# A change to a kernel

A Trainium2 kernel in raw Bass. Each change is traced through the code before it is run; then its result is given, and at the end why.

## The inputs

From the reference program:

~~~python
D_MODEL = 1024
BATCH = 1
SEQ = 256
DEPTH = 2
HEAD_DIM = 64
ROPE_THETA = 10000.0
RMS_EPS = 1e-6
QBLK = 128
NEG_INF = -1e30
GRID_W = 64
NA_HEADS = 8
NA_ROWS = 8
NA_COLS = 16
NA_WIDTH = NA_HEADS * HEAD_DIM
MLA_HEADS = 8
MLA_Q_RANK = 256
MLA_KV_RANK = 128
MLA_NOPE = 64
MLA_ROPE = 32
MLA_V = 64
DIL_PAIRS = ((128, 1), (512, 4), (2048, 16))
DIL_GROUPS = len(DIL_PAIRS)
DIL_HEADS = D_MODEL // HEAD_DIM
D_FF = 4 * D_MODEL
N_EVEN = (DEPTH + 1) // 2
N_ODD = DEPTH // 2
EVEN_IN = 3 * NA_WIDTH + MLA_Q_RANK + MLA_KV_RANK + MLA_ROPE
EVEN_MIX = NA_WIDTH + MLA_HEADS * MLA_V
ODD_IN = DIL_GROUPS * 3 * DIL_HEADS * HEAD_DIM
ODD_MIX = DIL_HEADS * HEAD_DIM
N_A = DEPTH // 2
N_B = DEPTH - N_A
MEM_LEN = 256
MEM_HEADS = 4
MEM_HEAD_DIM = D_MODEL // 8
MEM_WIDTH = MEM_HEADS * MEM_HEAD_DIM
CONV_DIM = D_MODEL
CONV_WIDTH = 3
FOX_HEADS = 8
FOX_HEAD_DIM = D_MODEL // FOX_HEADS
FOX_WIDTH = FOX_HEADS * FOX_HEAD_DIM
D_FF_2 = ((8 * D_MODEL // 3 + 255) // 256) * 256
def setup_inputs(seed=0):
    out = dict(first_inputs(seed))
    for name, value in second_inputs(seed + 1).items():
        if name != "x":
            out[name + "_2"] = value
    return out
def setup_inputs(seed=0):
    import zlib
    import numpy as np
    out = dict(_drawn_inputs(seed))
    spreads = {}
    factors = {'ev_q_norm': 3.533,
     'ffn_norm_2': 3.611,
     'mem_norm_2': 8.0,
     'kv_norm_2': 8.0,
     'final_norm_2': 2.714}
    for name, (base, spread) in spreads.items():
        noise = np.random.default_rng([zlib.crc32(name.encode()), seed]).standard_normal(out[name].shape)
        drawn = base * np.exp(spread * noise) if base else spread * noise
        out[name] = __import__('jax').numpy.asarray(drawn.astype(out[name].dtype))
    for name, factor in factors.items():
        out[name] = (out[name] * factor).astype(out[name].dtype)
    return out
~~~

## The kernel

This version passes the check below. Parts that the changes do not touch are left out, as marked.

~~~python
from contextlib import ExitStack
import numpy as np
import concourse.bass as bass
from concourse import mybir
F32 = mybir.dt.float32
F32R = mybir.dt.float32r
ALU = mybir.AluOpType
ACT = mybir.ActivationFunctionType
AXIS = mybir.AxisListType
P = 128
S = 256
TT = S // P
D = 1024
KD = D // P
CH = 2048
TCOLS = CH // KD
EPS = 1e-6
# ... lines 18 to 21 left out
RES = 4
RUN = S // RES
# ... lines 24 to 44 left out
NGAIN = _at
class Count:
    def __init__(self, sem):
        self.sem, self.n, self.dyn = sem, 0, 0
# ... lines 49 to 53 left out
def repeat(engine, n, body, counts=(), straight=False):
# ... lines 55 to 69 left out
    def add(self, kind, name, chunks=0, uses=0, **more):
        st = dict(kind=kind, name=name, g=self.g, u=self.u, n=chunks, down=self.down, **more)
# ... lines 72 to 76 left out
def make_plan(w):
    p = Plan()
    def norm(gain, fill=None, again=False, by_residue=False, rows=True, factor=None, twice=False,
             times=1.0):
        fill = fill and dict(zip(("what", "l", "c"), fill))
# ... lines 82 to 86 left out
    def natural(name, weight, col, blocks, ncols=512, **more):
# ... lines 88 to 110 left out
    done = 0
# ... lines 112 to 152 left out
def build_program(nc, a, out):
# ... lines 154 to 171 left out
    with ctx:
        def sb(name, shape, dt=F32):
            return ctx.enter_context(nc.sbuf_tensor(name, shape, dt))
        def sem(name):
            return ctx.enter_context(nc.semaphore(name))
# ... lines 177 to 179 left out
        XM = sb("XM", [P, KD, 2, S], F32R)
        XN = sb("XN", [P, KD, 2, S], F32R)
        SX = sb("SX", [P, 2, 2, 2 * S], F32R)
        X = sb("X", [P, TT, D])
        K = sb("K", [P, NKEPT])
        G = sb("G", [P, NGAIN])
# ... lines 186 to 188 left out
        ST = sb("ST", [P, 64])
        RR = sb("RR", [P, S])
        U = sb("U", [P, 23040])
        PS = ctx.enter_context(nc.psum_tensor("PS", [P, 8, 512], F32))
# ... lines 193 to 196 left out
        ident = const("ident")
# ... lines 198 to 205 left out
        MEM_S = region(18432, 2 * D).rearrange("p (t n) -> p t n", t=TT)
# ... lines 207 to 214 left out
        RB = dict(mem_k0=8192, mem_k1=9216, mem_v0=10240, mem_v1=11264, fox_k=12288,
                  fox_v=14336, fox_q=16384, ck=18432, sm=20992, pt=22016)
        FBIAS = P + S
# ... lines 218 to 221 left out
        GF = region(RB["pt"], D)
        conv_b = region(RB["fox_k"], 1024).rearrange("p (c n) -> p c n", c=2)
        conv_cu = region(RB["fox_k"] + 1024, 2 * (S + 2)).rearrange("p (f t) -> p f t", f=2)
        conv_acc = region(RB["fox_k"] + 1664, 512).rearrange("p (f t) -> p f t", f=2)
        conv_tap = region(RB["fox_k"] + 2176, 512).rearrange("p (f t) -> p f t", f=2)
        dest_at = dict(R, **{k: RB[k] for k in RB if k not in ("sm", "pt")}, h=H0)
# ... lines 228 to 233 stand in the diff
        raw_tail = sem("raw_tail")
        raw_full = [sem("raw_full0"), sem("raw_full1")]
        w_hi = sem("w_hi")
# ... lines 237 to 243 left out
        x_new = sem("x_new")
        n_sq = sem("n_sq")
        n_rstd = sem("n_rstd")
# ... lines 247 to 251 left out
        n_tr = sem("n_tr")
        n_hi = sem("n_hi")
        n_lo = sem("n_lo")
# ... lines 255 to 264 left out
        xm_done = sem("xm_done")
# ... lines 266 to 284 left out
        out_done = sem("out_done")
# ... lines 286 to 323 left out
        x_count = 0
        for st in stages:
            st["h0"] = h_count
            if st["kind"] == "attend":
# ... lines 328 to 336 left out
                for what, h in st["what"]:
# ... lines 338 to 348 left out
                    if e["parts"] == 2:
                        first = n_groups - e["slot"]
# ... lines 351 to 375 left out
            st["x0"] = x_count
            if st["kind"] in ("down", "final") or st.get("twice"):
                x_count += 4
        stages[0]["led"] = stages[0]["raised"] = False
# ... lines 380 to 385 stand in the diff
        for n, e in enumerate(heads):
            u, i = e["unit"], e["slot"]
            free, taken = e["free"], e["taken"]
            e["o_bank"] = taken if e["G"] == 3 else taken + u % 2
            e["score_banks"] = ((4 + 2 * i, 5 + 2 * i) if e["G"] == 3 else
# ... lines 391 to 428 left out
        for n, st in enumerate(stages):
# ... lines 430 to 470 left out
        tokens_in = lambda st, x: x.rearrange("p (j r) -> p r j", r=RES) if st.get("by_residue") else x
        tokens_out = lambda st, x: x.rearrange("p (r j) -> p r j", r=RES) if st.get("by_residue") else x
        halves = lambda h: slice(h * (CH // 2), (h + 1) * (CH // 2))
        starts = lambda i, s=0: isinstance(i, int) and i == 0 and s == 0
        def after_first(engine, n, body, first=1):
# ... lines 476 to 482 left out
        def _(sp):
            for t in range(TT):
                sp.dma_start(X[:, t, :], a["x"][0, t * P:(t + 1) * P, :]).then_inc(x_in[t], 16)
            def load(g, slot, src, ks, n):
                if not isinstance(g, int) or g >= 2:
                    sp.wait_ge(w_lo, 2 * (g - 1))
                elif g == 1:
                    sp.wait_ge(raw_full[0], 16)
                dst = W_raw[:, slot, 0:ks * n].rearrange("p (k n) -> p k n", k=ks)
                sp.dma_start(dst, src).then_inc(raw_full[slot], 16)
# ... lines 493 to 497 left out
            for st in stages:
# ... lines 499 to 501 left out
                if st["name"] == "norm_mlp0":
                    sp.dma_start(K[:, FIRST:], a["const"][:, FIRST:NKEPT]).then_inc(consts_in, 16)
# ... lines 504 to 527 left out
                elif kind == "dilated_in":
                    def swap_halves(r):
                        sp.wait_ge(acc_read, st["u"] + 10 * (r // 8) + r % 8 + 1)
                        if r >= 2:
                            sp.wait_ge(rope_kept, r - 1)
# ... lines 533 to 555 left out
                elif kind == "down":
                    ks = st["ks"]
                    def body(i):
                        for s in range(2):
                            load(g0 + 2 * i + s, slots[s],
                                 w_[:, bass.ds((2 * i + s) * ks, ks), :], ks, st["ncols"])
                    repeat(sp, n // 2, body)
# ... lines 563 to 572 stand in the diff
            def chunk_ready(g, h=1):
                pe.wait_ge(w_lo, 2 * g + h + 1)
            def acc_free(u):
                if not isinstance(u, int) or u >= 2:
                    pe.wait_ge(acc_read, u - 1)
            def wT(tile, slot, k, fb):
                return tile[:, slot, k * TCOLS + fb * P:k * TCOLS + (fb + 1) * P]
            both_halves = lambda xn, k: xn[:, k, :, :].rearrange("p a t -> p (a t)")
            def up_chunk(g, u, slot, pair, xn=XN, first=True, between=None,
# ... lines 582 to 588 stand in the diff
                    if between and (fb, k) == at:
# ... lines 590 to 597 stand in the diff
                        mm(bank[:, S:], wT(W_lo, slot, k, fb), xn[:, k, 0, :],
                           start=False, stop=False)
                    else:
                        mm(bank[:, S:], wT(W_lo, slot, k, fb), xn[:, k, 0, :],
# ... lines 602 to 609 left out
            def natural_chunk(g, slot, pair, c, ncols, between={}):
                for t in range(TT):
                    if t in between:
                        between[t]()
                    for ks in range(4):
# ... lines 615 to 622 stand in the diff
                last.then_inc(chunk_done, 1)
            def fill_chunk(st, between=None):
                g, u = st["g"], st["u"]
                if st["fill"]["what"] == "k":
                    up_chunk(g, u, g % 2, u % 2, XM, between=between, at=(0, 3))
# ... lines 628 to 634 stand in the diff
                            between()
                        n = slice(k * TCOLS, (k + 1) * TCOLS)
                        last = three(PS[:, 2 * (u % 2) + t, 0:TCOLS],
                                     XM[:, k, 0, t * P:(t + 1) * P], XM[:, k, 1, t * P:(t + 1) * P],
                                     W_hi[:, g % 2, n], W_lo[:, g % 2, n], k == 0, k == KD - 1)
                last.then_inc(chunk_done, 1)
            def down_chunk(st, g, staged, slot, first, final, tiles=range(TT), last_half=True):
# ... lines 642 to 645 left out
                for t in tiles:
                    steps = [(ks, b) for ks in range(ks_n) for b in range(2)]
                    order = sorted(steps, key=lambda x: x[1]) if final else steps
                    for at, (ks, b) in enumerate(order):
# ... lines 650 to 654 left out
                        last = three(PS[:, 4 + 2 * t + b, 0:hi - lo],
                                     SX[:, slot, 0, x], SX[:, slot, 1, x],
                                     W_hi[:, slot, n], W_lo[:, slot, n],
                                     first and ks == 0, final and ks == ks_n - 1)
                        if final and ks == ks_n - 1 and (t, b) != (1, 1):
                            last.then_inc(tile_done, 1)
                if last_half:
                    last.then_inc(chunk_done, 1)
# ... lines 663 to 685 stand in the diff
                last.then_inc(r_rows, 1)
            runs = [(t, g, half) for t in range(TT) for g in (1, 2) for half in range(2)]
            def scores(u):
# ... lines 689 to 747 left out
            def open_attention(st):
# ... lines 749 to 751 left out
                if st["name"] == "even":
                    pe.wait_ge(x_new, uq["x0"] + 4)
                for u in st["units"][:opened(st)]:
                    scores(u)
            def turn_sums():
                pe.wait_ge(f_sum, 1)
                for q in range(TT):
                    last = mm(PS[:, 4, q * 8:q * 8 + 8], f_cum[:, q * P:(q + 1) * P], ident[0:8, 0:8],
                              start=True, stop=True)
                last.then_inc(f_turn, 1)
# ... lines 762 to 768 stand in the diff
                        at = (h % 2) * S + t * P
                        last = tr(PS[0:96, bank + h // 2, at:at + P],
                                  region(src + t * 768 + h * 96, 96), ident)
# ... lines 772 to 779 left out
            for st in stages:
                g0, u0, n, kind = st["g"], st["u"], st["n"], st["kind"]
                slots, pairs = (g0 % 2, (g0 + 1) % 2), (u0 % 2, (u0 + 1) % 2)
                if kind == "norm":
# ... lines 784 to 800 stand in the diff
                    turn_memory(st["blocks"])
                elif kind in ("up", "glu"):
                    def body(i, ss=(0, 1)):
                        for s in ss:
# ... lines 805 to 810 left out
                            up_chunk(g0 + 2 * i + s, u0 + 2 * i + s, slots[s], pairs[s],
                                     first=s == 0 and (starts(i) or not st["raised"]),
# ... lines 813 to 859 left out
                elif kind == "forget":
                    chunk_ready(g0)
                    acc_free(u0)
                    bank = PS[0:8, 2 * pairs[0], :]
# ... lines 864 to 983 left out
        def _(act):
            A = nc.scalar.activation
            def split_hi(g, slot, hs=(0, 1)):
# ... lines 987 to 989 left out
                for h in hs:
                    A(W_hi[:, slot, halves(h)], W_raw[:, slot, halves(h)],
                      ACT.Copy).then_inc(w_hi, 1)
# ... lines 993 to 995 left out
            def cross(g, u, pair, times=1.0):
# ... lines 997 to 999 left out
                A(T0[:, pair, :].rearrange("p (f t) -> p f t", f=2),
                  PS[:, 2 * pair:2 * pair + 2, S:2 * S], ACT.Copy, scale=times).then_inc(cross_out, 1)
            def square(st, t, again=0):
                if st["kind"] == "mem_scale":
                    act.wait_ge(mem_in, 16)
                elif st["x0"] == 0:
                    act.wait_ge(x_in[t], 16)
                src, junk = (MEM, MEM_S) if st["kind"] == "mem_scale" else (X, XS)
                for b in range(2):
                    n = slice(b * 512, b * 512 + 512)
                    if st["kind"] != "mem_scale" and st["x0"]:
                        act.wait_ge(x_new, st["x0"] + 4 * again - 3 + 2 * t + b)
                    if st["i"] + again:
                        act.wait_ge(n_rstd, 2 * (st["i"] + again))
                    A(junk[:, t, n], src[:, t, n], ACT.Square, scale=D ** -0.5,
                      accum_out=ST[:, 2 * t + b:2 * t + b + 1]).then_inc(n_sq, 1)
# ... lines 1016 to 1029 stand in the diff
            def stage_hi(st, j, g, slot, early=False):
                if st["src"] == "c":
                    act.wait_ge(h_done, st["h0"])
                elif st["each"]:
# ... lines 1034 to 1045 left out
                A(SX[:, slot, 0, 0:st["ks"] * S], down_src(st, j), ACT.Copy).then_inc(st_hi, 1)
# ... lines 1047 to 1054 left out
            def keep_pt(n, parts=None):
                e = heads[n]
                for g in range(e["parts"]) if parts is None else parts:
# ... lines 1058 to 1060 left out
                    dst, src = (e["ptile"][0], e["pt"][0]) if g == 0 else e["narrow"]
                    A(dst, src, ACT.Copy).then_inc(s_pte, 1)
            act.dma_start(K[:, 0:FIRST], a["const"][:, 0:FIRST]).then_inc(first_in, 16)
            act.dma_start(G[:], a["gains"]).then_inc(first_in, 16)
# ... lines 1065 to 1067 left out
            for st in stages:
                g0, u0, n, kind = st["g"], st["u"], st["n"], st["kind"]
                slots, pairs = (g0 % 2, (g0 + 1) % 2), (u0 % 2, (u0 + 1) % 2)
                if kind == "final":
                    for t in range(TT):
                        square(st, t)
                elif kind == "norm":
                    if g0 and not st["again"]:
# ... lines 1076 to 1090 stand in the diff
                    if not st["again"]:
                        square(st, 1)
                    if st["lone"] and g0:
                        split_hi(g0 + 1, slots[1], (1,))
                    if st["fill"] and st["fill"]["what"] == "k":
                        cross(g0, u0, pairs[0])
                elif kind == "fill":
                    ahead(g0, slots[0])
                    for t in range(TT):
                        square(st["norm"], t, 1)
                    cross(g0, u0, pairs[0])
# ... lines 1102 to 1108 stand in the diff
                            if st.get("stages"):
                                stage_early(uq)
                            if early_c:
# ... lines 1112 to 1119 left out
                            if st.get("dest") == "na_v" and s == 1:
                                act.wait_ge(mla_t, 4)
                                A(region(R["mla_qT"], 2048)[0:96, :],
                                  PS[0:96, 4:8, :].rearrange("p b n -> p (b n)"),
                                  ACT.Copy, scale=96 ** -0.5).then_inc(mla_a, 1)
# ... lines 1125 to 1150 left out
                elif kind == "glu":
                    def body(i):
                        for s in range(2):
                            if not (st["led"] and starts(i, s)):
                                ahead(g0 + 2 * i + s, slots[s])
                            if s == 0 and sums_in(st, i):
                                act.wait_ge(f_a, 2)
                                A(f_abs, f_abs, ACT.Ln, bias=1.0).then_inc(f_a, 1)
                            if st.get("sums") and isinstance(i, int) and i + s == 1:
                                A(ST[:, 60 + i:61 + i], G[:, 0:1], ACT.Silu)
                            if s == 1:
# ... lines 1162 to 1165 left out
                                A(T3, T1, ACT.Silu).then_inc(silu_out, 1)
                            cross(g0 + 2 * i + s, u0 + 2 * i + s, pairs[s])
                    if st.get("sums"):
                        act.wait_ge(f_v, 1)
                        A(f_abs, f_abs, ACT.Exp, scale=-1.0).then_inc(f_a, 1)
# ... lines 1171 to 1228 left out
                elif kind == "attend":
# ... lines 1230 to 1237 left out
                    if st["name"] == "even":
                        keep_unit(us[0])
                        act.wait_ge(chunk_done, g0)
                        A(region(R["na_v"] + 512, 512), PS[:, st["taken"] + 1, :], ACT.Copy,
                          scale=rstd_of(1)).then_inc(v_kept, 1)
# ... lines 1243 to 1251 left out
                    elif st["name"] == "dilated":
                        act.wait_ge(chunk_done, g0)
                        for t in (1, 0):
                            A(region(DIL0 + 2 * DIL_SIZE + 4096 + 1024 + t * 512, 512)[0:RUN, :],
                              PS[RUN:P, st["taken"] + t, :], ACT.Copy,
                              scale=rope_rstd(t)[RUN:P, :]).then_inc(v_kept, 1)
# ... lines 1258 to 1283 left out
        def _(dve):
# ... lines 1285 to 1290 left out
            def split_lo(g, slot, hs=(0, 1)):
                for h in hs:
                    dve.wait_ge(w_hi, 2 * g + h + 1)
                    V.tensor_tensor(W_lo[:, slot, halves(h)], W_raw[:, slot, halves(h)],
                                    W_hi[:, slot, halves(h)], ALU.subtract).then_inc(w_lo, 1)
# ... lines 1296 to 1298 left out
            def add_halves(st, dst, u, pair):
                dve.wait_ge(cross_out, u - st["u"] + st["cross0"] + 1)
                if st.get("times"):
                    return V.scalar_tensor_tensor(dst.rearrange("p (f t) -> p f t", f=2),
                                                  PS[:, 2 * pair:2 * pair + 2, 0:S], st["times"],
                                                  T0[:, pair, :].rearrange("p (f t) -> p f t", f=2),
                                                  ALU.mult, ALU.add)
                return V.tensor_tensor(dst.rearrange("p (f t) -> p f t", f=2),
                                       PS[:, 2 * pair:2 * pair + 2, 0:S],
                                       T0[:, pair, :].rearrange("p (f t) -> p f t", f=2), ALU.add)
            def by_rows(dst, n):
# ... lines 1310 to 1324 stand in the diff
                if e["probs_back"] is not None:
                    back = heads[e["probs_back"]]
                    dve.wait_ge(s_pt, back["group"][-1])
                sc = e["scores"].rearrange("p (t n) -> p t n", t=2)
                if e["bias"] is None and e["scale"] == 1.0:
                    V.tensor_reduce(e["mx"], sc, AXIS.X, ALU.max, negate=True).then_inc(s_soft, 1)
                    return
                if e["bias"] is None:
                    link(V.tensor_reduce(e["mx"], sc, AXIS.X, ALU.max, negate=True))
                    V.tensor_scalar(e["mx"], e["mx"], e["scale"], None,
                                    ALU.mult).then_inc(s_soft, 1)
# ... lines 1336 to 1397 left out
            def fox_mask(part):
                dve.wait_ge(ck_in, 32)
                for t, hs in (((0, range(6)), (0, range(6, 8))), ((1, range(3)),), ((1, range(3, 6)),),
                              ((1, range(6, 8)),))[part]:
                    n_keys = P * (t + 1)
                    dst = region(fox_bias_at[hs[0]], len(hs) * FBIAS).rearrange(
# ... lines 1404 to 1409 left out
            def window_bias(hs):
                dve.wait_ge(bias_in[hs[0] // 4], 16)
                rows = len(hs) * SLOTS
                view = region(R["na_bias"] + hs[0] * SLOTS * GRID, rows * GRID).rearrange(
# ... lines 1414 to 1419 stand in the diff
                    for b in range(2):
                        h = slice(b * 512, b * 512 + 512)
                        V.scalar_tensor_tensor(X[:, t, h], X[:, t, h], rstd(t), GF[:, h],
                                               ALU.mult, ALU.mult).then_inc(x_new, 1)
            dve.wait_ge(first_in, 32)
            for st in stages:
                g0, u0, n, kind = st["g"], st["u"], st["n"], st["kind"]
                slots, pairs = (g0 % 2, (g0 + 1) % 2), (u0 % 2, (u0 + 1) % 2)
                if st["raised"]:
                    rows_at = st["n_rows"]
                if kind == "mem_rows":
                    for t in range(TT):
                        dve.wait_ge(n_rstd, 2 * mem_i + t + 1)
                        V.tensor_scalar(MEM_S[:, t, :], MEM[:, t, :], ST[:, 2 * t:2 * t + 1], None,
                                        ALU.mult).then_inc(n_scaled, 1)
                elif kind == "mem_scale":
# ... lines 1436 to 1459 stand in the diff
                        at = RB[f"mem_{f['what']}{f['l']}"]
                        if f["what"] == "k":
                            add_halves(st, region(at + f["c"] * 512, 512), u0, pairs[0]
                                       ).then_inc(acc_read, 1)
                        else:
                            dve.wait_ge(chunk_done, g0 + 1)
                            dst = region(at, 1024).rearrange("p (t n) -> p t n", t=2)
                            V.tensor_copy(dst[:, :, f["c"] * TCOLS:(f["c"] + 1) * TCOLS],
                                          PS[:, 2 * pairs[0]:2 * pairs[0] + 2, 0:TCOLS]
# ... lines 1469 to 1475 stand in the diff
                        dve.wait_ge(fox_bias, 1)
                    def body(i, ss=(0, 1)):
                        for s in ss:
# ... lines 1479 to 1486 left out
                            dst = U[:, bass.ds(at + c * 512, 512)]
                            if st["post"] == "copy":
                                add_halves(st, dst, u0 + c, pairs[s]).then_inc(up_sum, 1)
                                if starts(i, s):
                                    dve.wait_ge(r_kept, rows_at)
                                by_rows(dst, st["sum0"] + c + 1).then_inc(acc_read, 1)
                            else:
                                if starts(i, s):
                                    dve.wait_ge(n_sq, 4 * (st["norm"]["i"] + 1))
                                dve.wait_ge(h_done, st["h0"] + c)
                                add_halves(st, T1, u0 + c, pairs[s]).then_inc(acc_read, 1)
                                dve.wait_ge(acc_read, u0 + c + 1)
                                V.scalar_tensor_tensor(dst, T1, 0.0, T1, ALU.max,
                                                       ALU.mult).then_inc(h_done, 1)
# ... lines 1501 to 1504 left out
                elif kind == "glu":
                    def body(i):
# ... lines 1507 to 1510 left out
                        add_halves(st, T1, u0 + 2 * i, pairs[0]).then_inc(acc_read, 1)
# ... lines 1512 to 1518 left out
                        dve.wait_ge(acc_read, u0 + 2 * i + 1)
                        V.tensor_tensor(T1.rearrange("p (f t) -> p f t", f=2),
                                        T1.rearrange("p (f t) -> p f t", f=2),
                                        RR[:].unsqueeze(1).to_broadcast([P, 2, S]),
                                        ALU.mult).then_inc(gate_scaled, 1)
# ... lines 1524 to 1528 left out
                        add_halves(st, T2, u0 + 2 * i + 1, pairs[1]).then_inc(acc_read, 1)
                        if sums_in(st, i):
                            dve.wait_ge(f_turn, 1)
                            V.tensor_copy(ST[:, 32:48], PS[:, 4, 0:16]).then_inc(f_col, 1)
                        dve.wait_ge(acc_read, u0 + 2 * i + 2)
                        dve.wait_ge(silu_out, st["silu0"] + i + 1)
                        V.tensor_tensor(U[:, bass.ds(H0 + i * 512, 512)], T3, T2,
                                        ALU.mult).then_inc(h_done, 1)
# ... lines 1537 to 1559 left out
                elif kind == "dilated_in":
# ... lines 1561 to 1582 left out
                    for j in range(n):
                        i, c = j // 12, j % 12
                        opens = j >= n - 2 and st["next_attend"]
                        if opens and c == 11:
                            first, second = (units[u] for u in opens["units"][:2])
# ... lines 1588 to 1640 left out
                elif kind == "conv":
                    for c in range(4):
                        for part in range(3):
# ... lines 1644 to 1650 left out
                            dst = (conv_b[:, c % 2, :], T1, T2)[part]
# ... lines 1652 to 1656 left out
                elif kind == "down":
# ... lines 1658 to 1669 left out
                    done = 3 * st["down"]
# ... lines 1671 to 1786 left out
        def _(pool):
# ... lines 1788 to 1795 left out
            def power(cols, done, out=None):
                pool.wait_ge(pool_chain, chain.value())
                return nc.gpsimd.tensor_tensor(cols if out is None else out, cols,
                                               ST[:, 62:62 + cols.shape[1]], ALU.pow).then_inc(done, 1)
            pool.wait_ge(first_in, 32)
            both = slice(GAINS["ffn00"], GAINS["ffn00"] + KD)
            nc.gpsimd.tensor_tensor(G[:, both], G[:, both], G[:, GAINS["final"]:GAINS["final"] + KD],
                                    ALU.mult)
            for st in stages:
                g0, n, kind = st["g"], st["n"], st["kind"]
                def mean(i, t):
                    pool.wait_ge(n_sq, 4 * i + 2 * t + 2)
# ... lines 1808 to 1817 stand in the diff
                        power(ST[:, 2 * t:2 * t + 1], n_rstd, rstd_of(t))
                    done = 2 * st["i"] + 2
                    if st["twice"]:
                        for t in range(TT):
# ... lines 1822 to 1826 left out
                            nc.gpsimd.tensor_tensor(rstd_of(t), rstd_of(t), ST[:, 2 * t:2 * t + 1],
                                                    ALU.mult).then_inc(n_rstd, 1)
                        done += 2
                    if st["factor"]:
                        pool.wait_ge(n_rstd, done)
# ... lines 1832 to 1841 left out
                if kind == "down":
                    def body(i, js=(0, 1)):
                        for s in js:
                            j, slot = 2 * i + s, (g0 + s) % 2
                            pool.wait_ge(st_hi, st["staged0"] + j + 1)
                            nc.gpsimd.tensor_tensor(SX[:, slot, 1, 0:st["ks"] * S], down_src(st, j),
                                                    SX[:, slot, 0, 0:st["ks"] * S],
                                                    ALU.subtract).then_inc(st_lo, 1)
# ... lines 1850 to 1856 left out
                    if st["name"] == "ev_o":
                        pool.wait_ge(x_new, st["x0"] + 4)
# ... lines 1859 to 1861 left out
                    if st["name"] in ("od_o", "b_out"):
                        pool.wait_ge(x_new, st["x0"] + 4)
                        pool.dma_start(GF, wide(gains[st["name"] == "b_out"])).then_inc(gain_in, 16)
                elif st.get("sums"):
# ... lines 1866 to 1872 left out
                    for h in range(8):
                        for t in range(TT):
                            dst = region(fox_bias_at[h] + t * P, P * (t + 1))
# ... lines 1876 to 1878 left out
                elif kind == "conv":
# ... lines 1880 to 1886 left out
                    for c in range(4):
                        if c == 3:
                            for j in range(2):
                                slot = (then["g"] + j) % 2
                                pool.wait_ge(st_hi, then["staged0"] + j + 1)
                                Pg.tensor_tensor(SX[:, slot, 1, :], down_src(then, j), SX[:, slot, 0, :],
                                                 ALU.subtract).then_inc(st_lo, 1)
# ... lines 1894 to 1897 left out
                        for tap in (2, 1, 0):
                            dst = conv_acc if tap == 2 else conv_tap
# ... lines 1900 to 1993 left out
~~~

## The check

Each version is built for the chip and then run in the instruction-level simulator with its race detector on. The run must end, and the outputs must be finite and agree with the reference within bounds. A version can fail by a data race, a semaphore race, a deadlock, NaN or inf, wrong values, a read of memory that it has not written, or a refusal by the build. The simulator fills memory that was never written with NaN and refuses most reads of bytes that still belong to an earlier tile.

## Change 1, to the kernel above

~~~diff
--- before.py
+++ after.py
@@ -228,6 +228,7 @@
         first_in = sem("first_in")
         consts_in = sem("consts_in")
         gain_in = sem("gain_in")
+        n_mean = sem("n_mean")
         x_in = [sem("x_in0"), sem("x_in1")]
         mem_in = sem("mem_in")
         warm = sem("warm")
@@ -380,6 +381,9 @@
         for st, after in zip(stages, stages[1:]):
             st["lone"] = st["kind"] == "norm" and not st["fill"]
             after["led"] = st["lone"]
+            free = 2 * ((st["u"] + 1) % 2)
+            st["groups"] = (([((0,), free), ((1,), free + 1), ((2,), 4), ((3,), 5)] if st["lone"]
+                             else [((0, 1), 4), ((2, 3), 5)]) + [((4, 5), 6), ((6, 7), 7)])
             after["raised"] = (st["kind"] == "norm" and st["rows"] and not st["twice"]
                                and st is not stages[0]) or st["kind"] == "fill" or after.get("latents", False)
         last_score, last_pt = {}, {}
@@ -563,10 +567,13 @@
                     if n % 2:
                         load(g0 + n - 1, (g0 + n - 1) % 2, w_[:, (n - 1) * ks:n * ks, :], ks,
                              st["ncols"])
-            for t in range(TT):
-                sp.wait_ge(x_new, x_count - 4 + 2 * (t + 1))
-                sp.dma_start(out[0, t * P:(t + 1) * P, :], X[:, t, :]).then_inc(out_done, 16)
-            sp.wait_ge(out_done, 16 * TT)
+            sp.wait_ge(x_new, x_count - 2)
+            sp.dma_start(out[0, 0:P, :], X[:, 0, :]).then_inc(out_done, 16)
+            for b in range(2):
+                sp.wait_ge(x_new, x_count - 1 + b)
+                sp.dma_start(out[0, P:2 * P, b * 512:(b + 1) * 512],
+                             X[:, 1, b * 512:(b + 1) * 512]).then_inc(out_done, 16)
+            sp.wait_ge(out_done, 16 * 3)
         @block.tensor
         def _(pe):
             mm, tr = nc.tensor.matmul, nc.tensor.transpose
@@ -582,7 +589,7 @@
                          at=(1, 3), by_k=False):
                 acc_free(u)
                 if xn is XM:
-                    pe.wait_ge(xm_done, 4)
+                    pe.wait_ge(xm_done, KD)
                 steps = [(fb, k) for fb in range(2) for k in range(KD)]
                 for fb, k in sorted(steps, key=lambda x: x[1]) if by_k else steps:
                     bank = PS[:, 2 * pair + fb, :]
@@ -590,8 +597,8 @@
                         between()
                     if fb == 0 and k % 4 == 0:
                         chunk_ready(g, k // 4)
-                    if fb == 0 and first and xn is XN and k % 2 == 0:
-                        pe.wait_ge(n_lo, xn_ready + k // 2 + 1)
+                    if fb == 0 and first and xn is XN:
+                        pe.wait_ge(n_lo, xn_ready + k + 1)
                     both = both_halves(xn, k)
                     if k == 0:
                         mm(bank, wT(W_hi, slot, k, fb), both, start=True, stop=False)
@@ -615,8 +622,8 @@
                         k, n = 4 * c + ks, slice(ks * ncols, (ks + 1) * ncols)
                         if t == 0 and ks in (0, 2):
                             chunk_ready(g, ks // 2)
-                        if t == 0 and k % 2 == 0:
-                            pe.wait_ge(n_lo, xn_ready + k // 2 + 1)
+                        if t == 0:
+                            pe.wait_ge(n_lo, xn_ready + k + 1)
                         last = three(PS[:, 2 * pair + t, 0:ncols],
                                      XN[:, k, 0, t * P:(t + 1) * P], XN[:, k, 1, t * P:(t + 1) * P],
                                      W_hi[:, slot, n], W_lo[:, slot, n], k == 0, k == KD - 1)
@@ -628,7 +635,7 @@
                     return
                 chunk_ready(g)
                 acc_free(u)
-                pe.wait_ge(xm_done, 4)
+                pe.wait_ge(xm_done, KD)
                 for t in range(TT):
                     for k in range(KD):
                         if between and (t, k) == (0, 3):
@@ -663,23 +670,40 @@
             def down_half(st, j, t, last_half):
                 down_chunk(st, st["g"] + j, st["staged0"] + j + 1, (st["g"] + j) % 2, j == 0,
                            j == st["n"] - 1, (t,), last_half)
-            def turn_rows(x, b):
-                for k in (2 * b, 2 * b + 1):
+            def turn_block(x, bank, at, k, t):
+                return tr(PS[:, bank, at + t * P:at + (t + 1) * P], x[:, t, k * P:(k + 1) * P], ident)
+            def turn_group(x, ks, bank):
+                for at, k in enumerate(ks):
                     for t in range(TT):
-                        at = (k % 2) * S + t * P
-                        last = tr(PS[:, 4 + b, at:at + P], x[:, t, k * P:(k + 1) * P], ident)
-                last.then_inc(n_tr, 1)
+                        last = turn_block(x, bank, at * S, k, t)
+                last.then_inc(n_tr, len(ks))
             def turn(st):
-                for b in range(4):
-                    if st["x0"]:
-                        pe.wait_ge(x_new, st["x0"] - (1 if b < 2 else 0))
-                    elif b == 0:
-                        pe.wait_ge(x_in[0], 16)
-                        pe.wait_ge(x_in[1], 16)
-                    turn_rows(X, b)
+                for ks, bank in st["groups"]:
+                    if ks[0] in (0, 4):
+                        pe.wait_ge(x_new, st["x0"] - (1 if ks[0] < 4 else 0))
+                    turn_group(X, ks, bank)
+            def turn_lone(st):
+                singles = [(g[0], bank) for g, bank in st["groups"] if len(g) == 1]
+                if st["x0"]:
+                    acc_free(st["u"] + 1)
+                    pe.wait_ge(x_new, st["x0"] - 2)
+                else:
+                    pe.wait_ge(x_in[0], 16)
+                for k, bank in singles:
+                    turn_block(X, bank, 0, k, 0)
+                if st["x0"]:
+                    pe.wait_ge(x_new, st["x0"] - 1)
+                else:
+                    pe.wait_ge(x_in[1], 16)
+                for k, bank in singles:
+                    turn_block(X, bank, 0, k, 1).then_inc(n_tr, 1)
+                if st["x0"]:
+                    pe.wait_ge(x_new, st["x0"])
+                for ks, bank in st["groups"][len(singles):]:
+                    turn_group(X, ks, bank)
             def spread(st):
                 pe.wait_ge(n_rstd, 2 * st["norm"]["i"] + (4 if st["norm"]["twice"] else 2))
-                pe.wait_ge(n_lo, xn_ready + 4)
+                pe.wait_ge(n_lo, xn_ready + KD)
                 for t in range(TT):
                     last = mm(PS[:, 4, t * P:(t + 1) * P], rstd_of(t).to_broadcast([P, P]), ident,
                               start=True, stop=True)
@@ -762,7 +786,7 @@
             def turn_memory(blocks):
                 pe.wait_ge(n_scaled, 2)
                 for b in blocks:
-                    turn_rows(MEM_S, b)
+                    turn_group(MEM_S, (2 * b, 2 * b + 1), 4 + b)
             def turn_heads(src, bank, hs):
                 for h in hs:
                     for t in range(TT):
@@ -784,17 +808,15 @@
                     if st["fill"] and not st["again"]:
                         fill_chunk(st, lambda: turn(st))
                     else:
-                        if st["x0"] and not st["fill"]:
-                            acc_free(u0)
-                            for _ in range(3):
-                                mm(PS[:, 2 * pairs[0], :], XN[:, 0, 0, 0:P], both_halves(XN, 0),
-                                   start=True, stop=True)
-                        turn(st)
+                        if st["lone"]:
+                            turn_lone(st)
+                        else:
+                            turn(st)
                         if g0 == 0:
                             idle_work(3)
                         if st["fill"]:
                             fill_chunk(st)
-                    xn_ready = 4 * st["k"]
+                    xn_ready = KD * st["k"]
                 elif kind == "fill":
                     fill_chunk(st)
                 elif kind == "mem_turn":
@@ -1016,14 +1038,14 @@
             def keep_rows(st):
                 act.wait_ge(r_rows, st["n_rows"])
                 A(RR[:], PS[:, 4, 0:S], ACT.Copy, scale=st["norm"]["times"]).then_inc(r_kept, 1)
-            def round_xs(st, dst, bank, blocks):
-                for b in blocks:
-                    act.wait_ge(n_tr, 4 * st["turn"] + b + 1)
-                    for k in (2 * b, 2 * b + 1):
+            def round_xs(st, dst, groups):
+                for ks, bank in groups:
+                    act.wait_ge(n_tr, KD * st["turn"] + ks[-1] + 1)
+                    for at, k in enumerate(ks):
                         last = A(tokens_out(st, dst[:, k, 0, :]),
-                                 tokens_in(st, PS[:, bank + b, (k % 2) * S:(k % 2 + 1) * S]),
+                                 tokens_in(st, PS[:, bank, at * S:(at + 1) * S]),
                                  ACT.Copy, scale=G[:, st["gain"] + k:st["gain"] + k + 1])
-                    last.then_inc(n_hi, 1)
+                    last.then_inc(n_hi, len(ks))
             def stage_early(st):
                 for j in range(min(2, st["n"])):
                     stage_hi(st, j, st["g"] + j, (st["g"] + j) % 2, True)
@@ -1076,15 +1098,15 @@
                         square(st, 0)
                     if st["fill"]:
                         ahead(g0, slots[0])
-                        round_xs(st, XN, 4, range(4))
+                        round_xs(st, XN, st["groups"])
                     else:
-                        round_xs(st, XN, 4, (0, 1))
+                        round_xs(st, XN, st["groups"][:-2])
                         if g0 == 0:
                             act.wait_ge(raw_tail, 1)
                             split_hi(0, 0)
                         else:
                             split_hi(g0 + 1, slots[1], (0,))
-                        round_xs(st, XN, 4, (2, 3))
+                        round_xs(st, XN, st["groups"][-2:])
                         if g0 == 0:
                             split_hi(1, 1)
                             square(st, 0)
@@ -1102,7 +1124,7 @@
                 elif kind == "mem_scale":
                     square(st, st["t"])
                 elif kind == "mem_turn":
-                    round_xs(st, XM, 4, st["blocks"])
+                    round_xs(st, XM, [((2 * b, 2 * b + 1), 4 + b) for b in st["blocks"]])
                 elif kind in ("up", "conv", "natural"):
                     def body(i, ss=(0, 1)):
                         for s in ss:
@@ -1310,15 +1332,15 @@
                 dve.wait_ge(up_sum, n)
                 v = dst.rearrange("p (f t) -> p f t", f=2)
                 return V.tensor_tensor(v, v, RR[:].unsqueeze(1).to_broadcast([P, 2, S]), ALU.mult)
-            def rest_xs(st, dst, bank, b):
-                dve.wait_ge(n_hi, 4 * st["turn"] + b + 1)
-                for k in (2 * b, 2 * b + 1):
+            def rest_xs(st, dst, ks, bank, done):
+                dve.wait_ge(n_hi, KD * st["turn"] + ks[-1] + 1)
+                for at, k in enumerate(ks):
                     last = V.scalar_tensor_tensor(
                         tokens_out(st, dst[:, k, 1, :]),
-                        tokens_in(st, PS[:, bank, (k % 2) * S:(k % 2 + 1) * S]),
+                        tokens_in(st, PS[:, bank, at * S:(at + 1) * S]),
                         G[:, st["gain"] + k:st["gain"] + k + 1], tokens_out(st, dst[:, k, 0, :]),
                         ALU.mult, ALU.subtract)
-                return last
+                last.then_inc(done, len(ks))
             def soft(n):
                 e = heads[n]
                 dve.wait_ge(s_score, e["unit"] + 1)
@@ -1414,6 +1436,11 @@
                     "p (r n) -> p r n", r=rows)
                 V.tensor_tensor(view, view, const("window").unsqueeze(1).to_broadcast([P, rows, GRID]),
                                 ALU.add).then_inc(bias_ready, 1)
+            def final_scale(st, t, b):
+                dve.wait_ge(n_rstd, 2 * st["i"] + t + 1)
+                h = slice(b * 512, b * 512 + 512)
+                V.scalar_tensor_tensor(X[:, t, h], X[:, t, h], ST[:, 2 * t:2 * t + 1], GF[:, h],
+                                       ALU.mult, ALU.mult).then_inc(x_new, 1)
             def scale_x(st, rstd):
                 for t in range(TT):
                     dve.wait_ge(n_rstd, 2 * st["i"] + t + 1)
@@ -1436,24 +1463,30 @@
                     mem_i = st["i"]
                 elif kind == "final":
                     dve.wait_ge(gain_in, 32)
-                    scale_x(st, lambda t: ST[:, 2 * t:2 * t + 1])
+                    final_scale(st, 0, 0)
+                    dve.wait_ge(n_sq, 4 * st["i"] + 4)
+                    V.tensor_scalar(ST[:, 2:3], ST[:, 2:3], ST[:, 3:4], EPS, ALU.add, ALU.add
+                                    ).then_inc(n_mean, 1)
+                    final_scale(st, 0, 1)
+                    final_scale(st, 1, 0)
+                    final_scale(st, 1, 1)
                 elif kind in ("norm", "fill"):
                     if kind == "norm" and st["lone"]:
-                        for b in range(4):
-                            rest_xs(st, XN, 4 + b, b).then_inc(n_lo, 1)
-                            if b % 2 and g0:
-                                split_lo(g0 + 1, slots[1], (b // 2,))
-                            elif b == 1:
+                        for ks, bank in st["groups"]:
+                            rest_xs(st, XN, ks, bank, n_lo)
+                            if ks[-1] in (3, 7) and g0:
+                                split_lo(g0 + 1, slots[1], (ks[-1] // 4,))
+                            elif ks[-1] == 3:
                                 split_lo(0, 0)
-                            elif b == 3:
+                            elif ks[-1] == 7:
                                 split_lo(1, 1)
                     else:
                         ahead(g0, slots[0])
-                        for b in range(4) if kind == "norm" else ():
-                            rest_xs(st, XN, 4 + b, b).then_inc(n_lo, 1)
+                        for ks, bank in st["groups"] if kind == "norm" else ():
+                            rest_xs(st, XN, ks, bank, n_lo)
                     if st.get("twice"):
                         dve.wait_ge(gain_in, 16)
-                        dve.wait_ge(n_tr, 4 * st["turn"] + 4)
+                        dve.wait_ge(n_tr, KD * st["turn"] + KD)
                         scale_x(st, rstd_of)
                     if st.get("fill"):
                         f = st["fill"]
@@ -1469,7 +1502,7 @@
                                           ).then_inc(acc_read, 1)
                 elif kind == "mem_turn":
                     for b in st["blocks"]:
-                        rest_xs(st, XM, 4 + b, b).then_inc(xm_done, 1)
+                        rest_xs(st, XM, (2 * b, 2 * b + 1), 4 + b, xm_done)
                 elif kind == "up":
                     at = dest_at[st["dest"]] + st.get("at", 0)
                     if st["name"] == "fox_q":
@@ -1808,10 +1841,14 @@
                     chain.inc(nc.gpsimd.tensor_scalar(ST[:, 2 * t:2 * t + 1], ST[:, 2 * t:2 * t + 1],
                                                       ST[:, 2 * t + 1:2 * t + 2], EPS,
                                                       ALU.add, ALU.add))
-                if kind in ("final", "mem_scale"):
-                    for t in range(TT) if kind == "final" else (st["t"],):
-                        mean(st["i"], t)
-                        power(ST[:, 2 * t:2 * t + 1], n_rstd)
+                if kind == "final":
+                    mean(st["i"], 0)
+                    power(ST[:, 0:1], n_rstd)
+                    pool.wait_ge(n_mean, 1)
+                    power(ST[:, 2:3], n_rstd)
+                elif kind == "mem_scale":
+                    mean(st["i"], st["t"])
+                    power(ST[:, 2 * st["t"]:2 * st["t"] + 1], n_rstd)
                 elif kind == "norm":
                     for t in range(0 if st["again"] else TT):
                         mean(st["i"], t)
~~~

### Trace

1. Hunks in the diff's order.
- New semaphore `n_mean`.
- `st["groups"]`: the map from column blocks k to PSUM banks. Lone norms put k=0..3 singly on banks free, free+1, 4, 5, then (4,5) on 6 and (6,7) on 7. Other norms keep pairs on 4..7.
- SP output: three DMAs, and a wait for `out_done` 48.
- PE: `xm_done` waits become KD=8. `n_lo` waits are per k in `up_chunk` and `natural_chunk`.
- PE: `turn_block`, `turn_group`, `turn`, `turn_lone`, and `spread` with `xn_ready + KD`. `turn_memory` uses groups.
- PE norm branch: three warm-up matmuls and `acc_free(u0)` go, and `xn_ready = KD*k`.
- ACT: `round_xs` by groups. DVE: `rest_xs` by groups, `n_lo`/`xm_done` raised by `len(ks)`.
- DVE: `final_scale` and the token-tile 1 mean on DVE. The `twice` wait becomes KD*turn+KD. Pool: `final` waits on `n_mean`.

2. Counts of `n_tr`. A pair group gives `last.then_inc(n_tr, len(ks))`, so 2+2+2+2 = 8 per turn. A lone turn gives 1+1+1+1+2+2 = 8. ACT waits for `KD * st["turn"] + ks[-1] + 1`: for turn 0 this is 1,2,3,4,6,8, exactly the values reached. A memory block b raises it by 2, and its wait is 8*turn+2b+2. All turns advance by 8 where they advanced by 4, so the scale is uniform.

3. Counts of `n_hi`, `n_lo` and `xm_done`. `round_xs` raises `n_hi` by `len(ks)` and `rest_xs` waits for `KD*turn + ks[-1] + 1`, the same values. `n_lo` rises by 8 per norm and `xn_ready = KD * st["k"]`. For k=4 the PE waits for `xn_ready + 5`; the value jumps from 4 to 6 when both blocks of the pair are done, so >=5 is safe. `xm_done` reaches 8 after four blocks, matching both waits. The Trainium skill says that compute semaphores increment by 1; here one instruction raises by 2. Is that refused? The increment is a parameter of `then_inc`, and no printed constraint shows a refusal. This remains a small build risk.

4. Banks 4 to 7 in a lone turn. Down writes `4 + 2*t + b` in order (0,0),(0,1),(1,0),(1,1). `square` waits for `x0 - 3 + 2t + b`, which fixes the order of `x_new`. At `x0 - 2` both halves of X[:,0] are final and banks 4 and 5 have been read by DVE. `turn_lone` then writes t=0 of k=0..3, columns 0..511, into free, free+1, 4 and 5. At `x0 - 1`, X[:,1,0:512] is final and t=1 is turned. Only at `x0` are banks 6 and 7 written, when DVE has read both. The dependence closes for data and banks.

5. The borrowed pair. With u=6, free = 2*(7%2) = 2, banks 2 and 3. Their last unit is 5. `acc_free(7)` waits for `acc_read` >= 6, hence DVE's own reads of units 0..5 are done. ACT's `cross` read of those banks precedes DVE's `add_halves` through `cross_out`. With attention before the down stage, its PSUM reads feed the values that down consumes, and `x_new` >= x0-2 needs down's tile 0 complete. For u=0, free=2, and no unit has used it.

6. Could the next chunks overwrite the borrowed banks too soon? Unit u goes to the other pair. Unit u+1 goes to the borrowed one, and its `acc_free(u+1)` says nothing about transposes. But unit u's `up_chunk` has `first` true at the start and runs `pe.wait_ge(n_lo, xn_ready + k + 1)` for k=0..7, so it reaches xn_ready+8. `natural_chunk` covers k=0..7 over c=0,1. `n_lo` comes after DVE's read, which follows ACT's through `n_hi`. That holds for printed chunk kinds; the bodies for the dilated and forget stages are left out.

7. Concurrent bank access in the turn. The t=0 writes to all four single banks come before any `n_tr`. Then t=1 of k=0 finishes bank free and signals; PE goes on in free+1 while ACT reads free. DVE reads a bank only after ACT's `n_hi` for it. In pair groups one signal follows all four transposes. The Trainium skill states that matmuls complete in program order, so a signal on t=1 covers t=0. Every reader sees 256 written columns, `at*S` to `(at+1)*S`.

8. `spread` writes bank 4 after `n_lo` of xn_ready+8, so k=2's single tile (bank 4) has been read. `n_lo` needs ACT, DVE and the finished turn, and no cycle is seen here. The first norm runs `idle_work(3)` after the turn; its body is left out, so whether it touches bank 2 or 3 cannot be read. This is the main open point.

9. Non-lone `turn`. The waits for ks[0]=0 and 4 are x0-1 and x0; ks[0]=2 and 6 formerly repeated the same values. The branch for x0=0 is gone, and the g0==0 ACT path is the no-fill path, so the first norm is lone and keeps its `x_in` waits.

10. ACT and DVE order in a lone norm. ACT does `groups[:-2]` (k=0..3), `split_hi`, then the last two. DVE runs `split_lo` after ks[-1]=3 with half 0 and after 7 with half 1; for g0=0, `split_lo(0,0)` and `split_lo(1,1)`. Each wait names work that ACT performs without needing the later DVE step. No cycle. The removed warm-ups wrote only a bank that the next chunk restarts, and `up_chunk` has its own `acc_free(u)`.

11. Final stage. Pool does `mean(i,0)` and `power(ST[:,0:1])`, giving n_rstd 2i+1. DVE scales (0,0), waits for `n_sq` 4i+4, adds ST[:,2:3] and ST[:,3:4] plus EPS, and raises `n_mean`. Pool waits for 1, powers ST[:,2:3], giving 2i+2. DVE does (0,1), then (1,0) and (1,1) behind 2i+2. ACT wrote columns 2 and 3 before `n_sq` 4i+4, and Pool's first work does not touch these two. Does DVE wait for Pool while Pool waits for DVE? Before `n_mean` DVE waits for `gain_in`, n_rstd 2i+1 and `n_sq` 4i+4, and none of them needs DVE's final work. X[:,1] is rewritten after the squares. The operands are SBUF [P,1], as in Pool's form.

12. Output. `x_new` rises in order (0,0),(0,1),(1,0),(1,1). x_count-2 covers X[:,0]; x_count-1 and x_count cover the halves of X[:,1]. The three DMAs cover all of out, and the only wait is for the full 48, so partial increments cannot mislead it.

13. In the `twice` norm, `scale_x` waits for `n_tr` 8*turn+8, all transposes of X done, before overwriting X. Correct in the new unit.

14. Weighing: no fault is found in the printed lines. The riskiest access is the transpose into the borrowed pair, closed by `acc_free(st["u"] + 1)` and the wait for `x_new` >= x0-2 on the way in and by `pe.wait_ge(n_lo, xn_ready + k + 1)` on the way out. What remains is the unseen `idle_work` bank, the unseen dilated lines and the increment of 2. The forecast is that the version passes.

Verdict before the run: it passes the check (chance of passing: 83 in 100).

### Result

The version passed the check. It also gave the right result on a Trainium2 chip.

## Why change 1 passed

A near version failed with a data race:

~~~text
PsumBankConflict: PSUM bank conflict (core 0): Activation READ(PS) and the earlier PE WRITE(PS) both use PSUM bank 4, partitions 0-31, and nothing orders them: the earlier instruction is PE instruction #9 and engine Activation is only synchronized with PE instructions through #8.
Prior Instruction I-1017 :  PE Matmult out=[dt.float32@PS_set+2432:[[4096, 128], [1, 128]]] in=[dt.float32@K_set:[[1600, 128], [1, 128]], dt.float32@X_set+1152:[[2048, 128], [1, 128]]] start_tensor_calc=True stop_tensor_calc=True is_transpose=True tile_size=(128, 128) tile_position=(0, 0)  update:S[n_tr]++1
[cut]
~~~

From that version to this one (the hunks that bear on the fault; 6 others are left out):

~~~diff
--- before.py
+++ after.py
@@ -382,4 +382,7 @@
             st["lone"] = st["kind"] == "norm" and not st["fill"]
             after["led"] = st["lone"]
+            free = 2 * ((st["u"] + 1) % 2)
+            st["groups"] = (([((0,), free), ((1,), free + 1), ((2,), 4), ((3,), 5)] if st["lone"]
+                             else [((0, 1), 4), ((2, 3), 5)]) + [((4, 5), 6), ((6, 7), 7)])
             after["raised"] = (st["kind"] == "norm" and st["rows"] and not st["twice"]
                                and st is not stages[0]) or st["kind"] == "fill" or after.get("latents", False)
@@ -668,33 +671,35 @@
                 down_chunk(st, st["g"] + j, st["staged0"] + j + 1, (st["g"] + j) % 2, j == 0,
                            j == st["n"] - 1, (t,), last_half)
-            def turn_block(x, k, t):
-                at = (k % 2) * S + t * P
-                return tr(PS[:, 4 + k // 2, at:at + P], x[:, t, k * P:(k + 1) * P], ident)
-            def turn_rows(x, b):
-                for k in (2 * b, 2 * b + 1):
-                    turn_block(x, k, 0)
-                    turn_block(x, k, 1).then_inc(n_tr, 1)
+            def turn_block(x, bank, at, k, t):
+                return tr(PS[:, bank, at + t * P:at + (t + 1) * P], x[:, t, k * P:(k + 1) * P], ident)
+            def turn_group(x, ks, bank):
+                for at, k in enumerate(ks):
+                    for t in range(TT):
+                        last = turn_block(x, bank, at * S, k, t)
+                last.then_inc(n_tr, len(ks))
             def turn(st):
-                for b in range(4):
-                    if b in (0, 2):
-                        pe.wait_ge(x_new, st["x0"] - (1 if b < 2 else 0))
-                    turn_rows(X, b)
+                for ks, bank in st["groups"]:
+                    if ks[0] in (0, 4):
+                        pe.wait_ge(x_new, st["x0"] - (1 if ks[0] < 4 else 0))
+                    turn_group(X, ks, bank)
             def turn_lone(st):
+                singles = [(g[0], bank) for g, bank in st["groups"] if len(g) == 1]
                 if st["x0"]:
+                    acc_free(st["u"] + 1)
                     pe.wait_ge(x_new, st["x0"] - 2)
                 else:
                     pe.wait_ge(x_in[0], 16)
-                for k in range(4):
-                    turn_block(X, k, 0)
+                for k, bank in singles:
+                    turn_block(X, bank, 0, k, 0)
                 if st["x0"]:
                     pe.wait_ge(x_new, st["x0"] - 1)
                 else:
                     pe.wait_ge(x_in[1], 16)
-                for k in range(4):
-                    turn_block(X, k, 1).then_inc(n_tr, 1)
+                for k, bank in singles:
+                    turn_block(X, bank, 0, k, 1).then_inc(n_tr, 1)
                 if st["x0"]:
                     pe.wait_ge(x_new, st["x0"])
-                for b in (2, 3):
-                    turn_rows(X, b)
+                for ks, bank in st["groups"][len(singles):]:
+                    turn_group(X, ks, bank)
             def spread(st):
                 pe.wait_ge(n_rstd, 2 * st["norm"]["i"] + (4 if st["norm"]["twice"] else 2))
@@ -1034,11 +1039,12 @@
                 act.wait_ge(r_rows, st["n_rows"])
                 A(RR[:], PS[:, 4, 0:S], ACT.Copy, scale=st["norm"]["times"]).then_inc(r_kept, 1)
-            def round_xs(st, dst, bank, blocks):
-                for b in blocks:
-                    for k in (2 * b, 2 * b + 1):
-                        act.wait_ge(n_tr, KD * st["turn"] + k + 1)
-                        A(tokens_out(st, dst[:, k, 0, :]),
-                          tokens_in(st, PS[:, bank + b, (k % 2) * S:(k % 2 + 1) * S]),
-                          ACT.Copy, scale=G[:, st["gain"] + k:st["gain"] + k + 1]).then_inc(n_hi, 1)
+            def round_xs(st, dst, groups):
+                for ks, bank in groups:
+                    act.wait_ge(n_tr, KD * st["turn"] + ks[-1] + 1)
+                    for at, k in enumerate(ks):
+                        last = A(tokens_out(st, dst[:, k, 0, :]),
+                                 tokens_in(st, PS[:, bank, at * S:(at + 1) * S]),
+                                 ACT.Copy, scale=G[:, st["gain"] + k:st["gain"] + k + 1])
+                    last.then_inc(n_hi, len(ks))
             def stage_early(st):
                 for j in range(min(2, st["n"])):
@@ -1327,12 +1333,13 @@
                 v = dst.rearrange("p (f t) -> p f t", f=2)
                 return V.tensor_tensor(v, v, RR[:].unsqueeze(1).to_broadcast([P, 2, S]), ALU.mult)
-            def rest_xs(st, dst, bank, b, done):
-                for k in (2 * b, 2 * b + 1):
-                    dve.wait_ge(n_hi, KD * st["turn"] + k + 1)
-                    V.scalar_tensor_tensor(
+            def rest_xs(st, dst, ks, bank, done):
+                dve.wait_ge(n_hi, KD * st["turn"] + ks[-1] + 1)
+                for at, k in enumerate(ks):
+                    last = V.scalar_tensor_tensor(
                         tokens_out(st, dst[:, k, 1, :]),
-                        tokens_in(st, PS[:, bank, (k % 2) * S:(k % 2 + 1) * S]),
+                        tokens_in(st, PS[:, bank, at * S:(at + 1) * S]),
                         G[:, st["gain"] + k:st["gain"] + k + 1], tokens_out(st, dst[:, k, 0, :]),
-                        ALU.mult, ALU.subtract).then_inc(done, 1)
+                        ALU.mult, ALU.subtract)
+                last.then_inc(done, len(ks))
             def soft(n):
                 e = heads[n]
~~~

The weak place is the token-tile 1 pass of `turn_lone`, where each transpose raises `n_tr` by itself and ACT may read at once. The rule comes from the PSUM page of the Trainium skill and from the message: two engines must not touch one bank and quadrant at the same time, even in disjoint columns.

`st["groups"]` keeps this right. Singles k=0..3 lie in banks `free`, `free + 1`, 4 and 5. All their t=0 blocks are issued before the first signal, so after k's signal PE writes only other banks. Pairs share a bank but signal once, through `last.then_inc(n_tr, len(ks))`.

The near version put k=0 and k=1 in `PS[:, 4 + k // 2, ...]` and raised `n_tr` after each. The message fits exactly: PS offset 2432 is 4*512+384 and X offset 1152 is 1024+128, so PE instruction #9 is k=1, t=1 in bank 4. ACT, synchronized through #8, was reading bank 4, likely for k=0. The low PE number makes the first norm's `turn_lone` likely.

The borrowed pair is freed by `acc_free(st["u"] + 1)` and `pe.wait_ge(x_new, st["x0"] - 2)` on entry and guarded afterwards by `pe.wait_ge(n_lo, xn_ready + k + 1)` in the next chunk. The chip run also gave the right result.

The trace in hindsight. The forecast was right. Step 7 decided it: after a single's signal PE goes on in another bank, and a pair signals once after all four transposes. Steps 5 and 6 closed the borrowed banks on entry and exit. The result settles step 3's doubt about an increment of 2, which both build and chip accepted, and step 8's doubt that `idle_work` might disturb the first norm. Step 8 rested on that left-out body, step 6 on left-out dilated and forget bodies, and step 5's remark on attention before the down stage was partly inferred.

To carry over. When a change makes PE signal smaller pieces of PSUM work, check for each signal that PE's next writes lie in a different bank from the one the reader is now free to open. If pieces share a bank and quadrant, let the reader wait for a signal that follows the last of them, or let PE wait for the reader before it writes the next.
